# A change to a kernel

A Trainium2 kernel in Tile. Each change is traced through the code before it is run; then its result is given, and at the end why.

## The inputs

From the reference program:

~~~python
D_MODEL = 2048
BATCH = 1
SEQ = 256
DEPTH = 1
DEC_BATCH = 8
DEC_SEQ = 1
PAST_LEN = 1024
PAGE_SIZE = 128
N_HEADS = 16
N_KV_HEADS = 4
HEAD_DIM = 64
Q_PER_KV = N_HEADS // N_KV_HEADS
D_ATTN = N_HEADS * HEAD_DIM
D_KV = N_KV_HEADS * HEAD_DIM
WINDOW = 128
SSD_HEADS = 32
SSD_HEAD_DIM = 64
D_SSD = SSD_HEADS * SSD_HEAD_DIM
SSD_GROUPS = 4
HEADS_PER_GROUP = SSD_HEADS // SSD_GROUPS
D_STATE = 128
SSD_CONV = 4
SSD_CHUNK = 128
CONV_DIM = D_SSD + 2 * SSD_GROUPS * D_STATE
D_MIX = D_ATTN + D_SSD
IN_SPLITS = (D_ATTN, D_ATTN + D_KV, D_ATTN + 2 * D_KV, D_ATTN + 2 * D_KV + D_SSD,
             D_ATTN + 2 * D_KV + D_SSD + CONV_DIM)
D_IN = D_ATTN + 2 * D_KV + D_SSD + CONV_DIM + SSD_HEADS
N_MEM = 256
MEM_HEADS = 4
MEM_HEAD_DIM = 128
D_XATTN = MEM_HEADS * MEM_HEAD_DIM
D_FF = 11 * D_MODEL // 4
FFN_CONV = 3
EPS = 1e-6
kernel_name = 'hymba_swa_ssd_memxattn_convffn_step'
~~~

## The kernel

This version passes the check below. Parts that the changes do not touch are left out, as marked.

~~~python
from contextlib import ExitStack
import concourse.bass as bass
import concourse.tile as tile
from concourse import mybir
from concourse._compat import with_exitstack
F32 = mybir.dt.float32
F32R = mybir.dt.float32r
AF = mybir.ActivationFunctionType
ALU = mybir.AluOpType
AX = mybir.AxisListType
PSUM = bass.MemoryType.PSUM
D = 2048
KB = D // 128
TP, TS = 256, 8
T = TP + TS
EPS = 1e-6
DFF = 5632
FB = DFF // 128
NEG = -1e30
_PC = {}
def _cols():
    o = 0
    for name, n in (
        ("g_mix", KB), ("g_cross", KB), ("g_mem", KB), ("g_ffn", KB), ("g_ssd", KB), ("d_skip", KB),
        ("gq", 1), ("gk", 1), ("gcq", 1), ("gck", 1), ("sink_s", 1), ("sink_p", 16), ("a_bc", 32),
        ("cw", 4 * 24), ("cb", 24), ("fw", 3 * 88), ("fb", 88),
    ):
        _PC[name] = (o, o + n)
        o += n
    return o
NPC = _cols()
C_ID, C_ONE, C_BLK, C_TRI, C_HM, C_MASK, C_M4, C_SUM = 0, 128, 256, 384, 512, 640, 896, 900
NCST = 932
@with_exitstack
def hybrid_decoder_step_kernel(ctx: ExitStack, tc: tile.TileContext, I, O):
    nc = tc.nc
    V, S, P, PE = nc.vector, nc.scalar, nc.gpsimd, nc.tensor
    cpool = ctx.enter_context(tc.tile_pool(name="cpool", bufs=1))
    wpool = ctx.enter_context(tc.tile_pool(name="wpool", bufs=2))
    apool = ctx.enter_context(tc.tile_pool(name="apool", bufs=1))
    ps = ctx.enter_context(tc.tile_pool(name="ps", bufs=4, space=PSUM))
    banks = {"mm": 3, "s": 1, "t": 2, "x": 1, "y": 1}
    def psum(tag):
        return ps.tile([128, 512], F32, tag=tag, name=tag, bufs=banks[tag])
    def T3(pool, n, dt=F32, tag=None, name=None, bufs=None):
        return pool.tile([128, n, T], dt, tag=tag, name=name or tag, bufs=bufs)
    NPART, WBUFS = 1024, 4
    def raw_part(n=NPART):
        return wpool.tile([128, n], F32, tag="wraw", name="wraw", bufs=4)
    def weights(src, n=2048, into=None):
        out = []
        with tc.high_priority():
            for o in range(0, n, NPART):
# ... lines 54 to 58 left out
                else:
                    hi = wpool.tile([128, w], F32R, tag="whi", name="whi", bufs=WBUFS)
                    lo = wpool.tile([128, w], F32R, tag="wlo", name="wlo", bufs=WBUFS)
# ... lines 62 to 64 left out
        return out
    def split(hi, lo, x, g=None):
        if g is None:
            return S.copy(out=hi, in_=x), V.tensor_tensor(out=lo, in0=x, in1=hi.bitcast(F32), op=ALU.subtract)
        return (S.activation(out=hi, in_=x, func=AF.Copy, scale=g),
                V.scalar_tensor_tensor(out=lo, in0=x, scalar=g, in1=hi.bitcast(F32), op0=ALU.mult, op1=ALU.subtract))
    def mm3(out, wh, wl, xh, xl, start, stop):
        PE.matmul(out, wh, xh, start=start, stop=False)
        PE.matmul(out, wh, xl, start=False, stop=False)
        PE.matmul(out, wl, xh, start=False, stop=stop)
    def proj(units, acts, evac, n=T, nb=2, tag="mm"):
        outs = [psum(t) for t in (tag if isinstance(tag, list) else [tag] * nb)]
        for ui, (src, act) in enumerate(zip(units, acts)):
# ... lines 78 to 92 left out
    def quarters(name):
        return [T3(apool, 4, tag="R", name=f"{name}{i}", bufs=4) for i in range(4)]
    xT = quarters("xT")
    par = cpool.tile([128, NPC], F32, name="par")
    cst = cpool.tile([128, NCST], F32, name="cst")
    hcol = cpool.tile([32, 2], F32, name="hcol")
    wdt = T3(apool, 8, F32, "C", "wdt").rearrange("p a t -> p (a t)")[:, 0:512].rearrange("p (k c) -> p k c", c=32)
    w_in = I["w_in"]
    small = ctx.enter_context(tc.tile_pool(name="small", bufs=2))
    A = []
    for h in range(2):
        A.append((T3(apool, 8, F32R, "A", f"xh{h}", 4), T3(apool, 8, F32R, "A", f"xl{h}", 4)))
    def load_x(k, n):
        nc.sync.dma_start(out=xT[k // 4][:, k % 4:k % 4 + n, :], in_=I["xT"][:, k:k + n, :])
    def x_of(k):
        return xT[k // 4][:, k % 4, :], par[:, k:k + 1]
    def x_hi(k):
        x, g = x_of(k)
        return S.activation(out=A[k // 8][0][:, k % 8, :], in_=x, func=AF.Copy, scale=g)
    def x_lo(k):
        x, g = x_of(k)
        return V.scalar_tensor_tensor(out=A[k // 8][1][:, k % 8, :], in0=x, scalar=g, in1=A[k // 8][0][:, k % 8, :].bitcast(F32),
                                      op0=ALU.mult, op1=ALU.subtract)
    def unit_part(o=None):
        raw = raw_part()
        return (raw, *(wpool.tile([128, NPART], F32R, tag=t, name=t, bufs=WBUFS) for t in ("whi", "wlo")))
    pre = []
    def w_load(k, n, on=nc.sync):
        if k % 4 == 0:
            pre.append(unit_part())
        c = 256 * (k % 4)
        on.dma_start(out=pre[k // 4][0][:, c:c + 256 * n], in_=w_in[k // 8][:, 256 * (k % 8):256 * (k % 8 + n)])
    def w_piece(k, n):
        return (w[:, 256 * (k % 4):256 * (k % 4 + n)] for w in pre[k // 4])
    def w_hi(k, n):
        raw, hi, _ = w_piece(k, n)
        S.copy(out=hi, in_=raw)
    def w_lo(k, n):
        raw, hi, lo = w_piece(k, n)
        return V.tensor_tensor(out=lo, in0=raw, in1=hi.bitcast(F32), op=ALU.subtract)
    acc0 = small.tile([128, T], F32, tag="acc", bufs=1, name="acc0")
    table = small.tile([128, 1], F32, tag="r", bufs=2, name="table")
    dt_ps = psum("mm")
    first = [psum("t") for _ in range(2)]
    warm = psum("x")
    with tc.manual_schedule(engines={mybir.EngineType.SP, mybir.EngineType.PE, mybir.EngineType.Activation, mybir.EngineType.DVE}):
        V.memset(acc0, 0.0)
        load_x(0, 1)
        S.dma_start(out=par[:, 0:16], in_=I["par"][:, 0:16])
        w_load(0, 1, S)
        load_x(1, 1)
        w_load(1, 1, S)
        S.activation(out=table, in_=acc0[:, 0:1], func=AF.Copy)
        for _ in range(4):
            PE.matmul(warm[:, :T], acc0[:, 0:128], acc0, start=True, stop=True)
        for k in (2, 4, 6):
            load_x(k, 2)
            w_load(k, 2)
        for k in (0, 1):
            x_hi(k)
            raw, hi, _ = w_piece(k, 1)
            V.tensor_copy(out=hi, in_=raw)
            x_lo(k)
            w_lo(k, 1)
        for k in (2, 4, 6):
            x_hi(k)
            w_hi(k, 2)
            x_hi(k + 1)
            x_lo(k)
            w_lo(k, 2)
            x_lo(k + 1)
        w_load(8, 4)
# ... lines 165 to 170 left out
        for k in (8, 12):
            x_hi(k)
            w_hi(k, 4)
            for i in range(1, 4):
                x_hi(k + i)
            x_lo(k)
            w_lo(k, 4)
            for i in range(1, 4):
                x_lo(k + i)
        V.tensor_tensor(out=wdt, in0=wdt, in1=par[:, 0:16].unsqueeze(2).broadcast_to([128, KB, 32]), op=ALU.mult)
        for k in (16, 20):
            w_load(k, 4)
            w_hi(k, 4)
            wlast = w_lo(k, 4)
        nc.sync.dma_start(out=cst, in_=I["cst"])
        nc.sync.dma_start(out=par[:, 16:], in_=I["par"][:, 16:])
        nc.sync.dma_start(out=hcol, in_=I["hcol"])
        def first_k(k):
            wh, wl = (w.rearrange("p (k c) -> p k c", c=256)[:, k % 4, :] for w in pre[k // 4][1:])
            xh, xl = (a[:, k % 8, :] for a in A[k // 8])
            for i, (w, x) in enumerate(((wh, xh), (wh, xl), (wl, xh))):
                for m in range(2):
                    PE.matmul(first[m][:, :T], w[:, m * 128:(m + 1) * 128], x, start=k + i == 0, stop=k == KB - 1 and i == 2)
        def dt_round(r):
            for j in range(4):
                k = 4 * r + j
                PE.matmul(dt_ps[32 * j:32 * j + 32, :T], wdt[:, k, :], xT[k // 4][:, k % 4, :], start=r == 0, stop=r == 3)
        for k in range(KB):
            first_k(k)
# ... lines 200 to 202 left out
    def pc(name, i=0, n=1):
        o = _PC[name][0]
        return par[:, o + i:o + i + n]
    ident = cst[:, C_ID:C_ID + 128]
    ones = cst[:, C_ONE:C_ONE + 128]
    blk64 = cst[:, C_BLK:C_BLK + 128]
    tri = cst[:, C_TRI:C_TRI + 128]
    hm = cst[:, C_HM:C_HM + 128]
    maskb = cst[:, C_MASK:C_MASK + 256]
    eps = cpool.tile([128, 1], F32, name="eps")
    V.memset(eps, EPS)
    def tr(out, in_):
        k = in_.shape[0]
        PE.transpose(out, in_, cst[0:k, C_ID:C_ID + k])
    def rms(out, ss, n):
        S.activation(out=out, in_=ss, func=AF.Sqrt, bias=eps[0:out.shape[0]], scale=1.0 / n)
        V.reciprocal(out=out, in_=out)
    def sumsq(acc, x, first, w=T, on=P):
        if first:
            S.activation(out=acc, in_=x, func=AF.Square)
        else:
            sq = small.tile([128, T], F32, tag="sq", name="sq")
            S.activation(out=sq[:, :w], in_=x, func=AF.Square)
            on.tensor_tensor(out=acc, in0=acc, in1=sq[:, :w], op=ALU.add)
    def total(acc, n, name, w=T, pool=None):
        p = psum("y")
        PE.matmul(p[:, :w], ones, acc, start=True, stop=True)
        r = pool.tile([128, w], F32, name=name) if pool else small.tile([128, w], F32, tag="r", name=name, bufs=2)
        rms(r, p[:, :w], n)
        return r
    def col_rms(acc, name):
        p = psum("y")
        for c in range(2):
            PE.matmul(p[:, c:c + 1], acc[:, c * 128:c * 128 + 128], ones[:, 0:1], start=True, stop=True)
        t = cpool.tile([128, 2, 2], F32, name=name)
        rms(t[:, 0], p[:, 0:2], D)
        V.scalar_tensor_tensor(out=t[:, 1], in0=t[:, 0], scalar=1.0 / 128, in1=t[:, 0], op0=ALU.mult, op1=ALU.mult)
        return t
    cwh = pc("cw", 0, 120)
    V.tensor_scalar(out=cwh, in0=pc("cw", 0, 120), scalar1=0.5, scalar2=None, op0=ALU.mult)
    gq8 = cpool.tile([128, 1], F32, name="gq8")
    V.tensor_scalar(out=gq8, in0=pc("gq"), scalar1=0.125, scalar2=None, op0=ALU.mult)
    gssd = cpool.tile([128, KB], F32, name="gssd")
    V.tensor_scalar(out=gssd, in0=pc("g_ssd", 0, KB), scalar1=0.5, scalar2=None, op0=ALU.mult)
    gcq = cpool.tile([128, 1], F32, name="gcqs")
    V.tensor_scalar(out=gcq, in0=pc("gcq"), scalar1=128 ** -0.5, scalar2=None, op0=ALU.mult)
    sw = [T3(apool, 8, tag="B", name=f"sw{i}", bufs=4) for i in range(2)]
    with tc.issue_after(wlast.ins):
        for i in range(2):
            for j in range(2):
                S.activation(out=sw[i][:, 4 * j:4 * j + 4, :], in_=xT[2 * i + j], func=AF.Square)
            V.tensor_tensor(out=sw[i][:, 0:4, :], in0=sw[i][:, 0:4, :], in1=sw[i][:, 4:8, :], op=ALU.add)
    V.tensor_tensor(out=sw[0][:, 0:4, :], in0=sw[0][:, 0:4, :], in1=sw[1][:, 0:4, :], op=ALU.add)
    V.tensor_tensor(out=sw[0][:, 0:2, :], in0=sw[0][:, 0:2, :], in1=sw[0][:, 2:4, :], op=ALU.add)
    V.tensor_tensor(out=acc0, in0=sw[0][:, 0, :], in1=sw[0][:, 1, :], op=ALU.add)
    r0 = total(acc0, D, "r0")
    mix = ExitStack()
    mp = mix.enter_context(tc.tile_pool(name="mp", bufs=1))
    dram_la = tc.dram_tile([2, 32, 128], F32, name="dram_la")
    dram_ds = tc.dram_tile([32, 16], F32, name="dram_ds")
    dram_bc = tc.dram_tile([2, 32, 128], F32, name="dram_bc")
    t6 = apool.tile([32, 6, T], F32, tag="B", name="t6", bufs=4)
    t6n = iter(range(6))
    def t32(name):
        return t6[:, next(t6n), :]
    dtr = t32("dtr")
    with tc.high_priority():
        dt4 = small.tile([128, T], F32, tag="raw", name="dt4")
        V.tensor_tensor(out=dt4, in0=dt_ps[:, :T], in1=r0, op=ALU.mult)
    dt_sum = psum("x")
    PE.matmul(dt_sum[0:32, :T], cst[:, C_SUM:C_SUM + 32], dt4, start=True, stop=True)
    V.tensor_scalar(out=dtr, in0=dt_sum[0:32, :T], scalar1=hcol[:, 0:1], scalar2=None, op0=ALU.add)
    pair = [0]
    def in_pair(evac):
        i = pair[0]
        pair[0] += 1
        if i:
            proj([pre2 if i == 1 else w_in[2 * i], w_in[2 * i + 1]], A, evac, tag="t" if i > 13 and i % 2 else "mm")
        else:
            for m in range(2):
                with tc.high_priority():
                    evac(m, first[m][:, :T])
    cpast = apool.tile([128, 3, 24, 8], F32, tag="B", name="cpast", bufs=4)
    nc.sync.dma_start(out=cpast, in_=I["cpast"])
    kv = apool.tile([128, 2080], F32, tag="B", name="kv", bufs=4)
    kbd = kv[:, 0:1024].rearrange("p (a b c) -> p a b c", a=2, b=2)
    kn = kv[:, 1024:1552].rearrange("p (a t) -> p a t", a=2)
    vT = kv[:, 1552:2080].rearrange("p (a t) -> p a t", a=2)
    P.memset(kbd, 0.0)
    kcT = apool.tile([128, 16, 129], F32, tag="B", name="kcT", bufs=4)
    nc.sync.dma_start(out=kcT, in_=I["kcT"])
    vc = apool.tile([128, 16, 128], F32, tag="B", name="vc", bufs=4)
    nc.sync.dma_start(out=vc, in_=I["vc"])
    zz = apool.tile([128, 2, 4 * 136], F32, tag="B", name="zz", bufs=4)
    P.memset(zz, 0.0)
    zd = zz[:, :, 0:512].rearrange("p w (i c) -> p w i c", c=32)
    def zdiag(w, hs=slice(0, 128)):
        return zz[hs, w].rearrange("p (t x) -> p t x", x=136)[:, :, 0:128].rearrange("p t (j c) -> p t j c", c=32)
    qT = attn = T3(apool, 8, tag="C", name="attn")
    def headnorm(pm, r, gain, dst, red, n, w):
        raw = small.tile([128, T], F32, tag="raw", name="raw")
        with tc.high_priority():
            V.tensor_tensor(out=raw[:, :w], in0=pm, in1=r, op=ALU.mult)
        def side():
            sq = small.tile([128, T], F32, tag="sq", name="sq")
            S.activation(out=sq[:, :w], in_=raw[:, :w], func=AF.Square)
            p = psum("t")
            PE.matmul(p[:, :w], red, sq[:, :w], start=True, stop=True)
            rms(sq[:, :w], p[:, :w], n)
            V.scalar_tensor_tensor(out=dst, in0=raw[:, :w], scalar=gain, in1=sq[:, :w], op0=ALU.mult, op1=ALU.mult)
        return side
    def norm_pair(r, gain, dsts, red, n):
        sides = []
        in_pair(lambda m, pm: sides.append(headnorm(pm, r, gain, dsts[m], red, n, T)))
        for s in sides:
            s()
    norm_pair(r0, pc("gk"), [kn[:, m, :] for m in range(2)], blk64, 64)
    for pp in range(2):
        for h in range(2):
            hs = slice(64 * h, 64 * h + 64)
            S.activation(out=kbd[hs, pp, h, :], in_=kn[hs, pp, 0:TP], func=AF.Copy, scale=gq8[hs])
        V.tensor_copy(out=kcT[:, 8 * pp:8 * pp + 8, 128], in_=kn[:, pp, TP:T])
    nc.sync.dma_start(out=O["swa_k"], in_=kn[:, :, 128:256])
    nc.sync.dma_start(out=O["swa_ks"], in_=kcT)
    in_pair(lambda m, pm: V.tensor_tensor(out=vT[:, m, :], in0=pm, in1=r0, op=ALU.mult))
    nc.sync.dma_start(out=O["swa_v"], in_=vT[:, :, 128:])
    nc.sync.dma_start(out=O["swa_vs"], in_=vc)
    vn = mp.tile([128, 2, 2, 128], F32, name="vn")
    p = psum("y")
    for c in range(2):
        for pp in range(2):
            tr(p[:, (2 * c + pp) * 128:(2 * c + pp) * 128 + 128], vT[:, pp, c * 128:c * 128 + 128])
    S.copy(out=vn.rearrange("p a b c -> p (a b c)"), in_=p)
    ea = t32("ea")
    S.activation(out=ea, in_=dtr, func=AF.Abs)
    S.activation(out=ea, in_=ea, func=AF.Exp, scale=-1.0)
    s1 = t32("s1")
    V.tensor_scalar(out=s1, in0=ea, scalar1=2.0, scalar2=None, op0=ALU.add)
    V.reciprocal(out=s1, in_=s1)
    V.tensor_tensor(out=s1, in0=ea, in1=s1, op=ALU.mult)
    s2 = t32("s2")
    V.tensor_tensor(out=s2, in0=s1, in1=s1, op=ALU.mult)
    q = t32("q")
    V.tensor_scalar(out=q, in0=s2, scalar1=1.0 / 17, scalar2=None, op0=ALU.mult)
    for c in (15, 13, 11, 9, 7, 5, 3):
        V.scalar_tensor_tensor(out=q, in0=q, scalar=1.0 / c, in1=s2, op0=ALU.add, op1=ALU.mult)
    V.scalar_tensor_tensor(out=q, in0=q, scalar=1.0, in1=s1, op0=ALU.add, op1=ALU.mult)
    V.tensor_scalar(out=dtr, in0=dtr, scalar1=0.0, scalar2=None, op0=ALU.max)
    dtT = t32("dtT")
    V.scalar_tensor_tensor(out=dtT, in0=q, scalar=2.0, in1=dtr, op0=ALU.mult, op1=ALU.add)
    acol = mp.tile([32, 1], F32, name="acol")
    S.activation(out=acol, in_=hcol[:, 1:2], func=AF.Exp)
    V.tensor_scalar(out=acol, in0=acol, scalar1=-1.0, scalar2=None, op0=ALU.mult)
    abc = mp.tile([128, 32], F32, name="abc")
    S.activation(out=abc, in_=pc("a_bc", 0, 32), func=AF.Exp)
    V.tensor_scalar(out=abc, in0=abc, scalar1=-1.0, scalar2=None, op0=ALU.mult)
    dtn = mp.tile([128, 2, 32], F32, name="dtn")
    p = psum("x")
    for c in range(2):
        tr(p[:, c * 32:c * 32 + 32], dtT[:, c * 128:c * 128 + 128])
    V.tensor_copy(out=dtn, in_=p[:, :64].rearrange("p (c h) -> p c h", c=2))
    dtan = mp.tile([128, 2, 32], F32, name="dtan")
    V.tensor_tensor(out=dtan, in0=dtn, in1=abc.unsqueeze(1).broadcast_to([128, 2, 32]), op=ALU.mult)
    p = psum("x")
    dtan2 = dtan.rearrange("p c h -> p (c h)")
    PE.matmul(p[:, 0:64], tri, dtan2, start=True, stop=True)
    PE.matmul(p[:, 64:128], ones, dtan2, start=True, stop=True)
    for c in range(2):
        PE.matmul(p[0:32, 128 + c * 128:256 + c * 128], dtan[:, c, :], tri, start=True, stop=True)
    la = mp.tile([128, 64], F32, name="la")
    V.tensor_copy(out=la, in_=p[:, 0:64])
    de = mp.tile([128, 2, 32], F32, name="de")
    de2 = de.rearrange("p c h -> p (c h)")
    V.tensor_tensor(out=de2, in0=p[:, 64:128], in1=la, op=ALU.subtract)
    S.activation(out=de2, in_=de2, func=AF.Exp)
    V.tensor_tensor(out=de, in0=de, in1=dtn, op=ALU.mult)
    d1 = mp.tile([128, 32], F32, name="d1")
    S.activation(out=d1, in_=p[:, 96:128], func=AF.Exp)
    ring = []
    for i in range(3):
        u = mp.tile([128, 3 + T], F32, name=f"u{i}")
        P.memset(u[:, 0:3], 0.0)
        ring.append(u)
    ringn = [0]
    def next_u():
        ringn[0] += 1
        return ring[ringn[0] % 3]
    laT = next_u()[0:32, 3:259]
    V.tensor_copy(out=laT, in_=p[0:32, 128:384])
    nc.sync.dma_start(out=dram_la.rearrange("c h l -> h c l"), in_=laT.rearrange("p (c l) -> p c l", c=2))
    dsm = mp.tile([32, 2, 8], F32, name="dsm")
    V.tensor_copy(out=dsm[:, 0, :], in_=dtT[:, TP:T])
    S.activation(out=dsm[:, 1, :], in_=dtT[:, TP:T], func=AF.Exp, scale=acol)
    nc.sync.dma_start(out=dram_ds, in_=dsm.rearrange("p a b -> p (a b)"))
    ysam = mp.tile([128, KB, 8], F32, name="ysam")
    zsam = mp.tile([128, KB, 8], F32, name="zsam")
    dsb = cpool.tile([128, KB, 16], F32, name="dsb")
    xds = cpool.tile([128, KB, 8], F32, name="xds")
# ... lines 401 to 404 left out
    nsink = mp.tile([128, 16], F32, name="nsink")
    V.tensor_scalar(out=nsink, in0=pc("sink_p", 0, 16), scalar1=-1.0, scalar2=None, op0=ALU.mult)
    def attn_prompt(j, rq, nrq):
        pp = j // 4
        for c in range(2):
            nk = 128 * (c + 1)
            p = psum("s")
            s3 = p[:, 0:2 * nk].rearrange("p (h k) -> p h k", h=2)
            PE.matmul(s3, qT[:, j, c * 128:c * 128 + 128], kbd[:, pp, :, 0:nk], start=True, stop=True)
            e = mp.tile([128, 2, 256], F32, tag="h0", name="pe", bufs=3)
            ev = e[:, :, 0:nk]
            V.tensor_tensor(out=ev, in0=s3, in1=maskb[:, 256 - nk:256].unsqueeze(1).broadcast_to([128, 2, nk]), op=ALU.add)
            st = mp.tile([128, 8], F32, tag="st", name="st", bufs=4)
            mx, den, es = st[:, 0:2], st[:, 2:4], st[:, 4:6]
            V.tensor_reduce(out=mx, in_=ev, op=ALU.max, axis=AX.X)
            V.tensor_tensor(out=mx, in0=mx, in1=nrq[:, c, :], op=ALU.mult)
            V.tensor_tensor(out=mx, in0=mx, in1=nsink[:, 2 * j:2 * j + 2], op=ALU.min)
            V.tensor_tensor(out=es, in0=mx, in1=pc("sink_p", 2 * j, 2), op=ALU.add)
            S.activation(out=es, in_=es, func=AF.Exp)
            for h in range(2):
                S.activation(out=e[:, h, 0:nk], in_=e[:, h, 0:nk], func=AF.Exp, scale=rq[:, c, h:h + 1], bias=mx[:, h:h + 1],
                             accum_out=den[:, h:h + 1])
            V.tensor_tensor(out=den, in0=den, in1=es, op=ALU.add)
            V.reciprocal(out=den, in_=den)
            for h in range(2):
                V.tensor_scalar(out=e[:, h, 0:nk], in0=e[:, h, 0:nk], scalar1=den[:, h:h + 1], scalar2=None, op0=ALU.mult)
            p = psum("t")
            nb = c + 1
            for h in range(2):
                for kb in range(nb):
                    tr(p[:, (h * nb + kb) * 128:(h * nb + kb) * 128 + 128], e[:, h, kb * 128:kb * 128 + 128])
            pt = mp.tile([128, 4, 128], F32, tag="bc", name="pt", bufs=2)
            S.copy(out=pt[:, 0:2 * nb, :], in_=p[:, 0:2 * nk].rearrange("p (a q) -> p a q", q=128))
            o = psum("t")
            for h in range(2):
                for kb in range(nb):
                    PE.matmul(o[64 * h:64 * h + 64, 0:128], vn[:, kb, pp, 64 * h:64 * h + 64], pt[:, h * nb + kb, :],
                              start=kb == 0, stop=kb == nb - 1)
            marks["attn"] = S.copy(out=attn[:, j, c * 128:c * 128 + 128], in_=o[:, 0:128])
    marks = {}
    pq = psum("s")
    for jj in range(4):
        in_pair(lambda m, pm: V.tensor_tensor(out=qT[:, 2 * jj + m, :], in0=pm, in1=r0, op=ALU.mult))
        for j in (2 * jj, 2 * jj + 1):
            sq = small.tile([128, T], F32, tag="sq", name="sq")
            S.activation(out=sq[:, :TP], in_=qT[:, j, :TP], func=AF.Square)
            for c in range(2):
                PE.matmul(pq[:, 4 * j + 2 * c:4 * j + 2 * c + 2], sq[:, c * 128:c * 128 + 128], blk64[:, 0:128:64], start=True, stop=True)
    cpc = mp.tile([128, 24, 8], F32, name="cpc")
    ctmp = mp.tile([128, 2, TP], F32, tag="c", name="ctmp", bufs=2).rearrange("p a b -> p (a b)")[:, :192].rearrange("p (a b) -> p a b", b=8)
    def cwb(i):
        return cwh[:, i * 24:i * 24 + 24].unsqueeze(2).broadcast_to([128, 24, 8])
    V.tensor_tensor(out=cpc, in0=cpast[:, 0], in1=cwb(0), op=ALU.mult)
    for i in (1, 2):
        V.tensor_tensor(out=ctmp, in0=cpast[:, i], in1=cwb(i), op=ALU.mult)
        V.tensor_tensor(out=cpc, in0=cpc, in1=ctmp, op=ALU.add)
    V.tensor_tensor(out=cpc, in0=cpc, in1=cwb(4), op=ALU.add)
    rqs = mp.tile([128, 8, 2, 2], F32, name="rqs")
    rms(rqs.rearrange("p j c h -> p (j c h)"), pq[:, 0:32], 64)
    nrqs = mp.tile([128, 8, 2, 2], F32, name="nrqs")
    V.tensor_scalar(out=nrqs, in0=rqs, scalar1=-1.0, scalar2=None, op0=ALU.mult)
    for j in range(8):
        attn_prompt(j, rqs[:, j], nrqs[:, j])
    def attn_sample():
        qs = qT[:, :, TP:T]
        sq = mp.tile([128, 8, 8], F32, name="qs_sq")
        S.activation(out=sq, in_=qs, func=AF.Square)
        p = psum("t")
        PE.matmul(p[:, 0:64], blk64, sq.rearrange("p j b -> p (j b)"), start=True, stop=True)
        sq2 = sq.rearrange("p j b -> p (j b)")
        rms(sq2, p[:, 0:64], 64)
        V.scalar_tensor_tensor(out=sq, in0=qs, scalar=gq8, in1=sq, op0=ALU.mult, op1=ALU.mult)
        for h in range(2):
            hs = slice(64 * h, 64 * h + 64)
            for pp in range(2):
                V.tensor_copy(out=zdiag(0, hs)[:, 2 * pp:2 * pp + 2, :, 4 * h:4 * h + 4],
                              in_=sq[hs, 4 * pp:4 * pp + 4, :].rearrange("p g (q j) -> p q j g", j=4))
        p = psum("s")
        for t in range(4):
            for j in range(4):
                i = 4 * t + j
                PE.matmul(p[32 * j:32 * j + 32, 0:129], zd[:, 0, i, :], kcT[:, i, :], start=t == 0, stop=t == 3)
        sk = pc("sink_s")
        st = mp.tile([128, 8], F32, name="sts")
        mx, den, es = st[:, 0:1], st[:, 1:2], st[:, 2:3]
        V.tensor_reduce(out=mx, in_=p[:, 0:129], op=ALU.max, axis=AX.X)
        V.tensor_tensor(out=mx, in0=mx, in1=sk, op=ALU.max)
        V.tensor_scalar(out=mx, in0=mx, scalar1=-1.0, scalar2=None, op0=ALU.mult)
        S.activation(out=es, in_=sk, func=AF.Exp, bias=mx)
        e = mp.tile([128, 129], F32, tag="h0", name="es_e", bufs=3)
        S.activation(out=e, in_=p[:, 0:129], func=AF.Exp, bias=mx, accum_out=den)
        V.tensor_tensor(out=den, in0=den, in1=es, op=ALU.add)
        V.reciprocal(out=den, in_=den)
        V.tensor_scalar(out=e, in0=e, scalar1=den, scalar2=None, op0=ALU.mult)
        p = psum("t")
        tr(p[:, 0:128], e[:, 0:128])
        V.tensor_copy(out=zdiag(1)[:, :, :, 0:8], in_=p[:, 0:128].rearrange("p (j t c) -> p t j c", j=4, c=8))
        dg = mp.tile([128, 128], F32, tag="h0", name="dgs", bufs=3)
        V.tensor_scalar(out=dg, in0=ident, scalar1=e[:, 128:129], scalar2=None, op0=ALU.mult)
        o = psum("s")
        for t in range(4):
            for j in range(4):
                i = 4 * t + j
                PE.matmul(o[32 * j:32 * j + 32, 0:128], zd[:, 1, i, :], vc[:, i, :], start=t == 0, stop=t == 3)
        os_ = mp.tile([128, 128], F32, tag="bc", name="oss", bufs=2)
        S.copy(out=os_, in_=o[:, 0:128])
        o = psum("t")
        tr(o[:, 0:128], os_)
        PE.matmul(o[:, 128:256], hm, dg, start=True, stop=True)
        t = mp.tile([128, 2, 8, 8], F32, tag="bc", name="tso", bufs=2)
        for pp in range(2):
            V.tensor_tensor(out=t[:, pp].rearrange("p (q j) c -> p q j c", j=4),
                            in0=o[:, 128:256].rearrange("p (j a q c) -> p a q j c", j=4, a=2, q=2)[:, pp],
                            in1=vT[:, pp, TP:T].rearrange("p (q j) -> p q j", j=4).unsqueeze(3).broadcast_to([128, 2, 4, 8]), op=ALU.mult)
        t2 = t.rearrange("p a (q j) c -> p (a q) j c", j=4)
        V.tensor_tensor(out=t2, in0=t2, in1=o[:, 0:128].rearrange("p (j a c) -> p a j c", j=4, c=8), op=ALU.add)
        for pp in range(2):
            for h in range(2):
                hs = slice(64 * h, 64 * h + 64)
                V.tensor_copy(out=attn[hs, 4 * pp:4 * pp + 4, TP:T],
                              in_=t[hs, pp, :, 4 * h:4 * h + 4].rearrange("p b g -> p g b"))
    attn_sample()
    cnew = mp.tile([128, 24, 11], F32, name="cnew")
    def conv_blk(bi, pm):
        u = next_u()
        V.tensor_tensor(out=u[:, 3:], in0=pm, in1=r0, op=ALU.mult)
        return u
    def conv_side(b0, us, dst):
        c = mp.tile([128, 2, TP], F32, tag="c", name="c", bufs=2)
        for m, u in enumerate(us):
            bi = b0 + m
            V.tensor_copy(out=cnew[:, bi, :], in_=u[:, TP:])
            w = [cwh[:, i * 24 + bi:i * 24 + bi + 1] for i in range(4)]
            S.activation(out=c[:, m, :], in_=u[:, 0:TP], func=AF.Identity, scale=w[0], bias=cwh[:, 96 + bi:97 + bi])
            for i in range(1, 4):
                V.scalar_tensor_tensor(out=c[:, m, :], in0=u[:, i:i + TP], scalar=w[i], in1=c[:, m, :], op0=ALU.mult, op1=ALU.add)
        S.activation(out=dst, in_=c, func=AF.Tanh)
        V.scalar_tensor_tensor(out=dst, in0=dst, scalar=1.0, in1=c, op0=ALU.add, op1=ALU.mult)
    def conv_sample(b0, dst):
        c = mp.tile([128, 4, 8], F32, tag="csm", name="csm", bufs=1)
        V.tensor_tensor(out=c, in0=cnew[:, b0:b0 + 4, 3:11], in1=cwh[:, 72 + b0:76 + b0].unsqueeze(2).broadcast_to([128, 4, 8]), op=ALU.mult)
        V.tensor_tensor(out=c, in0=c, in1=cpc[:, b0:b0 + 4, :], op=ALU.add)
        th = mp.tile([128, 4, 8], F32, tag="tsm", name="tsm", bufs=1)
        S.activation(out=th, in_=c, func=AF.Tanh)
        V.scalar_tensor_tensor(out=dst, in0=th, scalar=1.0, in1=c, op0=ALU.add, op1=ALU.mult)
    BT = T3(mp, 4, tag="BT")
    CT = T3(mp, 4, tag="CT")
    def conv_pair(b0, dst):
        us = []
        in_pair(lambda m, pm: us.append(conv_blk(b0 + m, pm)))
        conv_side(b0, us, dst)
# ... lines 556 to 561 left out
    Bn = mp.tile([128, 2, 4, 128], F32, name="Bn")
# ... lines 563 to 566 left out
        S.copy(out=Bn[:, c, :, :], in_=p.rearrange("p (g n) -> p g n", g=4))
    for w, XT in enumerate((BT, CT)):
        p = psum("x")
        bcs = mp.tile([128, 32], F32, tag="bcs", name="bcs", bufs=2)
        V.tensor_copy(out=bcs.rearrange("p (g b) -> p g b", g=4), in_=XT[:, :, TP:T])
        tr(p[0:32, 0:128], bcs)
        bcr = mp.tile([32, 128], F32, tag="bcr", name="bcr", bufs=1)
        V.tensor_copy(out=bcr, in_=p[0:32, 0:128])
        nc.sync.dma_start(out=dram_bc[w], in_=bcr)
    xs = quarters("xs")
    def ssd_prompt(g):
        hs = slice(8 * g, 8 * g + 8)
        hp = mp.tile([128, 512], F32, tag="hp", name="hp", bufs=1)
        for c in range(2):
# ... lines 581 to 586 left out
            for hh in range(2):
                e = mp.tile([128, 4, 128], F32, tag="e", name="e", bufs=3)
# ... lines 589 to 599 left out
            xdt = mp.tile([128, 8, 64], F32, tag="xdt", name="xdt", bufs=2)
            V.tensor_tensor(out=xdt, in0=p.rearrange("p (h q) -> p h q", h=8),
                            in1=dtn[:, c, hs].unsqueeze(2).broadcast_to([128, 8, 64]), op=ALU.mult)
            xw = mp.tile([128, 8, 64], F32, tag="bc", name="xw", bufs=2)
# ... lines 604 to 613 left out
            if c == 1:
# ... lines 615 to 617 left out
                ti = mp.tile([128, 4, 128], F32, tag="bc", name="ti", bufs=2)
# ... lines 619 to 632 left out
    cbp = mp.tile([128, 32], F32, name="cbp")
    V.tensor_tensor(out=cbp.rearrange("p (g b) -> p g b", g=4), in0=BT[:, :, TP:T], in1=CT[:, :, TP:T], op=ALU.mult)
    p = psum("x")
    PE.matmul(p[:, 0:32], ones, cbp, start=True, stop=True)
    cbs = mp.tile([128, 4, 8], F32, name="cbs")
    V.tensor_copy(out=cbs.rearrange("p g b -> p (g b)"), in_=p[:, 0:32])
    ych = mp.tile([128, KB, 8], F32, name="ych")
    def ssd_sample(g):
        for q in range(2):
            rows = slice(4 * q, 4 * q + 4)
            cb = mp.tile([128, 4, 128], F32, tag="cb", name="cb", bufs=1)
            nc.gpsimd.dma_start(out=cb, in_=dram_bc[1][8 * g + 4 * q:8 * g + 4 * q + 4, :].partition_broadcast(128))
            for i in range(4):
                h0 = mp.tile([128, 4, 128], F32, tag="h0", name="h0", bufs=3)
                nc.gpsimd.dma_start(out=h0, in_=I["h0"][4 * g + i][:, rows, :])
                V.tensor_tensor(out=h0, in0=h0, in1=cb, op=ALU.mult)
                V.tensor_reduce(out=ych[:, 4 * g + i, rows], in_=h0, op=ALU.add, axis=AX.X)
    def conv_group(g):
        for i in (0, 2):
            conv_pair(4 * g + i, xs[g][:, i:i + 2, :TP])
        gs = slice(4 * g, 4 * g + 4)
        x = ysam[:, gs, :]
        conv_sample(4 * g, x)
        V.tensor_tensor(out=xds[:, gs, :], in0=x, in1=dsb[:, gs, 0:8], op=ALU.mult)
        V.tensor_tensor(out=x, in0=x, in1=pc("d_skip", 4 * g, 4).unsqueeze(2).broadcast_to([128, 4, 8]), op=ALU.mult)
    Y = [(T3(apool, 8, F32R, "B", f"yh{h}", 4), T3(apool, 8, F32R, "B", f"yl{h}", 4)) for h in range(2)]
    accy = small.tile([128, T], F32, tag="acc", bufs=1, name="accy")
    def z_pair(i):
        zs = []
        def ev(m, pm):
            z = next_u()[:, 3:]
            V.tensor_tensor(out=z, in0=pm, in1=r0, op=ALU.mult)
            V.tensor_copy(out=zsam[:, 2 * i + m, :], in_=z[:, TP:])
            zs.append(z[:, :TP])
        in_pair(ev)
        for m in range(2):
# ... lines 669 to 671 left out
            th = small.tile([128, T], F32, tag="raw", name="th")[:, :TP]
# ... lines 673 to 677 left out
    def gate_sample():
        t = mp.tile([128, 2, TP], F32, tag="c", name="ts1", bufs=2).rearrange("p a b -> p (a b)")[:, :8 * KB].rearrange("p (k b) -> p k b", b=8)
        V.tensor_tensor(out=ych, in0=ych, in1=dsb[:, :, 8:16], op=ALU.mult)
        V.tensor_tensor(out=ysam, in0=ysam, in1=ych, op=ALU.add)
        V.tensor_tensor(out=t.rearrange("p (g i) b -> p g i b", g=4), in0=xds.rearrange("p (g i) b -> p g i b", g=4),
                        in1=cbs.unsqueeze(2).broadcast_to([128, 4, 4, 8]), op=ALU.mult)
        V.tensor_tensor(out=ysam, in0=ysam, in1=t, op=ALU.add)
        V.tensor_tensor(out=ysam, in0=ysam, in1=zsam, op=ALU.mult)
        S.activation(out=zsam, in_=zsam, func=AF.Tanh, scale=0.5)
        V.scalar_tensor_tensor(out=ysam, in0=zsam, scalar=1.0, in1=ysam, op0=ALU.add, op1=ALU.mult)
        V.tensor_tensor(out=t, in0=ysam, in1=ysam, op=ALU.mult)
        V.tensor_reduce(out=accy[:, TP:], in_=t.rearrange("p k b -> p b k"), op=ALU.add, axis=AX.X)
        V.tensor_tensor(out=ysam, in0=ysam, in1=gssd.unsqueeze(2).broadcast_to([128, KB, 8]), op=ALU.mult)
# ... lines 691 to 693 left out
    def res_load():
        r = T3(apool, 4, tag="R", name=f"res{len(res)}", bufs=4)
        nc.sync.dma_start(out=r, in_=I["xT"][:, 4 * len(res):4 * len(res) + 4, :])
        res.append(r)
# ... lines 698 to 717 left out
    AT = (T3(apool, 8, F32R, "A", "ath", 4), T3(apool, 8, F32R, "A", "atl", 4))
# ... lines 719 to 723 left out
        def ev(m, pm, i=i):
            k = 2 * i + m
            x = res[k // 4][:, k % 4, :]
            V.tensor_tensor(out=x, in0=pm, in1=x, op=ALU.add)
# ... lines 728 to 735 left out
    xp = cr.enter_context(tc.tile_pool(name="xp", bufs=1))
    mraw = []
    for h in range(4):
        mr = xp.tile([128, 4, TP], F32, tag="mr", name="mraw", bufs=5)
        nc.sync.dma_start(out=mr, in_=I["memT"][:, 4 * h:4 * h + 4, :])
        mraw.append(mr)
    mh = [T3(apool, 8, F32R, "C", "mh0"), xp.tile([128, 8, TP], F32R, name="mh1")]
    ml = []
    accm = xp.tile([128, 512], F32, tag="e", name="accm", bufs=2)[:, :TP]
    def wide(name):
        return xp.tile([128, 4 * T], F32, tag="kt", name=name, bufs=4)
    sl = [wide("msq")[:, 0:4 * TP].rearrange("p (k t) -> p k t", k=4) for _ in range(3)]
    def fold(acc, w):
        V.tensor_tensor(out=w[:, 0:2, :], in0=w[:, 0:2, :], in1=w[:, 2:4, :], op=ALU.add)
        V.tensor_tensor(out=acc, in0=w[:, 0, :], in1=w[:, 1, :], op=ALU.add)
    def memory_sum(h):
        S.activation(out=sl[h % 3], in_=mraw[h], func=AF.Square)
        if h:
            V.tensor_tensor(out=sl[1], in0=sl[1], in1=sl[2 if h == 2 else 0], op=ALU.add)
        if h == 3:
            fold(accm, sl[1])
    sx = wide("xsq").rearrange("p (k t) -> p k t", k=4)
    def x1_sum(c):
        w = sx if c == 0 else wide("xsq").rearrange("p (k t) -> p k t", k=4)
        S.activation(out=w, in_=res[c], func=AF.Square)
        if c:
            V.tensor_tensor(out=sx, in0=sx, in1=w, op=ALU.add)
        if c == 3:
            fold(accx, sx)
    def memory_parts(k):
        if k % 4 == 0:
            ml.append(xp.tile([128, 4, TP], F32R, tag="mr", name="ml", bufs=5))
        split(*mem_hl(k), mraw[k // 4][:, k % 4, :], pc("g_mem", k))
    def mem_hl(k):
        return mh[k // 8][:, k % 8, :TP], ml[k // 4][:, k % 4, :]
    X1 = [(T3(apool, 8, F32R, "A", f"x1h{h}", 4), T3(apool, 8, F32R, "A", f"x1l{h}", 4)) for h in range(2)]
    accx = small.tile([128, T], F32, tag="acc", bufs=1, name="accx")
    for i in range(8):
        def ev(m, pm, i=i):
            k = 2 * i + m
            x = res[k // 4][:, k % 4, :]
            t = small.tile([128, T], F32, tag="raw", name="raw")
            V.tensor_tensor(out=t, in0=pm, in1=ry, op=ALU.mult)
            V.tensor_tensor(out=x, in0=t, in1=x, op=ALU.add)
            marks["x1"] = split(X1[k // 8][0][:, k % 8, :], X1[k // 8][1][:, k % 8, :], x, pc("g_cross", k))
# ... lines 781 to 792 left out
    def flat(name):
        return T3(apool, 8, tag="B", name=name, bufs=4).rearrange("p a t -> p (a t)")
# ... lines 795 to 799 left out
    qsp = xp.tile([128, 4, 32], F32, name="qsp")
    qq = xp.tile([128, 4, 32], F32, name="qq")
    qz = pp1[:, 1024:2056]
    pz = xp.tile([128, 2, 8, 32], F32, name="pz")
    for t in (qsp, qq, qz, pz):
        V.memset(t, 0.0)
    def head_rms(sqs, rc):
        p = psum("y")
        t = xp.tile([128, 2, 2], F32, tag="hr", name="hr", bufs=4)
        for c in range(2):
            for m in range(2):
                PE.matmul(p[:, 2 * c + m:2 * c + m + 1], sqs[m][:, c * 128:c * 128 + 128], ones[:, 0:1], start=True, stop=True)
            S.activation(out=t[:, c, :], in_=p[:, 2 * c:2 * c + 2], func=AF.Sqrt, bias=eps, scale=rc[:, 1, c:c + 1])
        V.reciprocal(out=t, in_=t)
        return t
    def q_pair(i):
        sqs = []
        def ev(m, pm):
            S.activation(out=qx[:, 2 * i + m, :], in_=pm[:, :TP], func=AF.Copy, scale=gcq)
            S.activation(out=qsp[:, 2 * i + m, 0:8], in_=pm[:, TP:], func=AF.Copy, scale=gcq)
            sq = small.tile([128, T], F32, tag="sq", name="sq")
            S.activation(out=sq, in_=pm, func=AF.Square)
            sqs.append(sq)
        proj([I["w_cq"][2 * i], I["w_cq"][2 * i + 1]], X1, ev)
        ms = slice(2 * i, 2 * i + 2)
        V.tensor_copy(out=qz.rearrange("p (b x) -> p b x", x=129)[:, :, 64 * i:64 * i + 64:32], in_=qsp[:, ms, 0:8].rearrange("p m b -> p b m"))
# ... lines 826 to 828 left out
        V.tensor_tensor(out=t, in0=t, in1=r1c[:, 0].unsqueeze(2).broadcast_to([128, 2, 2]), op=ALU.mult)
        return t
    def k_pair(i):
        sqs, raws = [], []
        def ev(m, pm):
            raw = small.tile([128, T], F32, tag="raw", name="raw")
            S.activation(out=raw[:, :TP], in_=pm, func=AF.Copy, scale=pc("gck"))
            raws.append(raw)
            sq = small.tile([128, T], F32, tag="sq", name="sq")
            S.activation(out=sq[:, :TP], in_=pm, func=AF.Square)
            sqs.append(sq)
        proj([I["w_ck"][2 * i], I["w_ck"][2 * i + 1]], [mem_hl, mem_hl], ev, n=TP)
        f = head_rms(sqs, rmc)
        for m in range(2):
            p = psum("t")
            for c in range(2):
                dg = xp.tile([128, 128], F32, tag="dg", name="dg", bufs=2)
# ... lines 846 to 848 left out
    def sample_probs():
# ... lines 850 to 858 left out
        st = xp.tile([128, 4], F32, name="sst")
# ... lines 860 to 865 left out
        e = xp.tile([128, 512], F32, tag="e", name="es", bufs=2)[:, 0:256]
# ... lines 867 to 876 left out
    def sample_out():
# ... lines 878 to 883 left out
        rs = xp.tile([128, 128], F32, tag="dg", name="rs", bufs=2)
# ... lines 885 to 894 left out
    def probs(h, f):
# ... lines 896 to 899 left out
        st = xp.tile([128, 4], F32, tag="st", name="st", bufs=4)
# ... lines 901 to 903 left out
        e = xp.tile([128, 512], F32, tag="e", name="e", bufs=2)
# ... lines 905 to 929 left out
    def out_head(h):
        pt = pts[h // 2][:, h % 2]
        o = psum("s" if h % 2 else "y")
        for kb in range(2):
            PE.matmul(o[:, 0:256], vx[:, kb, h * 128:h * 128 + 128], pt[:, kb, :], start=kb == 0, stop=kb == 1)
        S.copy(out=OH[:, h, :TP], in_=o[:, 0:256])
        V.tensor_tensor(out=OL[:, h, :TP], in0=o[:, 0:256], in1=OH[:, h, :TP].bitcast(F32), op=ALU.subtract)
    k_pair(0)
    r1c = col_rms(accx, "r1c")
    ax4 = xp.tile([128, 4, 32], F32, name="ax4")
# ... lines 940 to 943 left out
    r1s = cpool.tile([128, 2], F32, name="r1s")
# ... lines 945 to 953 left out
    OHL = T3(apool, 8, F32R, "A", "ohl", 4)
    OH, OL = OHL[:, 0:4, :], OHL[:, 4:8, :]
# ... lines 956 to 973 left out
    accx2 = small.tile([128, T], F32, tag="acc", bufs=1, name="accx2")
    def x2_ev(k, pm):
        x = res[k // 4][:, k % 4, :]
        V.tensor_tensor(out=x, in0=pm, in1=x, op=ALU.add)
        split(X2[k // 8][0][:, k % 8, :], X2[k // 8][1][:, k % 8, :], x, pc("g_ffn", k))
# ... lines 979 to 1003 left out
    fp = ctx.enter_context(tc.tile_pool(name="fp", bufs=1))
    fpast = fp.tile([128, 2, 88, 8], F32, name="fpast")
    nc.sync.dma_start(out=fpast, in_=I["fpast"])
    fnew = fp.tile([128, 88, 10], F32, name="fnew")
    fpc = fp.tile([128, 88, 8], F32, name="fpc")
    ftmp = fp.tile([128, 88, 8], F32, name="ftmp")
    bbs = {}
    hns = {}
    def new_state(k, q):
        g = k // 4
        if q == 0:
            if k % 4 == 0:
                bbs[g] = fp.tile([128, 8, 128], F32, tag="bb", name="bb", bufs=2)
                nc.sync.dma_start(out=bbs[g], in_=dram_bc[0][8 * g:8 * g + 8, :].partition_broadcast(128))
            hns[k] = fp.tile([128, 8, 128], F32, tag="hs", name="hn", bufs=3)
# ... lines 1019 to 1026 left out
    def past():
        def wb(i):
            return pc("fw", i * 88, 88).unsqueeze(2).broadcast_to([128, 88, 8])
        P.tensor_tensor(out=fpc, in0=fpast[:, 0], in1=wb(0), op=ALU.mult)
        P.tensor_tensor(out=ftmp, in0=fpast[:, 1], in1=wb(1), op=ALU.mult)
        P.tensor_tensor(out=fpc, in0=fpc, in1=ftmp, op=ALU.add)
        P.tensor_tensor(out=fpc, in0=fpc, in1=pc("fb", 0, 88).unsqueeze(2).broadcast_to([128, 88, 8]), op=ALU.add)
# ... lines 1034 to 1036 left out
    def up(g):
        H = (T3(apool, 8, F32R, "A", f"hh{g}", 4), T3(apool, 8, F32R, "A", f"hl{g}", 4))
        n = len(groups[g])
        for ii, i in enumerate(groups[g]):
            us = []
            def ev(m, pm, i=i):
                bi = i + FB * m
                u = fp.tile([128, 2 + T], F32, tag="u", name="u", bufs=4)
                P.memset(u[:, 0:2], 0.0)
                ffn["ev"] = V.tensor_tensor(out=u[:, 2:], in0=pm, in1=r2, op=ALU.mult)
                us.append(u)
# ... lines 1048 to 1051 left out
            for m in range(2):
# ... lines 1053 to 1055 left out
                c = fp.tile([128, TP], F32, tag="c", name="c", bufs=4)
# ... lines 1057 to 1069 left out
        for m in range(2):
            bi = b0 + FB * m
            t = fp.tile([128, 8, 8], F32, tag="sc", name="sc", bufs=4)[:, 0:n, :]
# ... lines 1073 to 1085 left out
            def ev(m, pm, b0=b0):
                k = b0 + m
                x = res[k // 4][:, k % 4, :]
                V.tensor_tensor(out=x, in0=pm, in1=x, op=ALU.add)
                if last:
                    nc.sync.dma_start(out=O["y"][:, k, :], in_=x)
# ... lines 1092 to 1101 left out
_OUTS = [
# ... lines 1103 to 1125 left out
    def feat(a):
        return f(a.T.reshape(-1, 128, a.shape[0]).transpose(1, 0, 2))
    def units(w, kb, c):
        k, n = w.shape
        u = w.reshape(k // (128 * kb), kb, 128, n // c, c).transpose(3, 0, 2, 1, 4)
        return f(u.reshape(n // c * (k // (128 * kb)), 128, kb * c))
    def col(a):
        return a.reshape(-1, 128).T
# ... lines 1134 to 1185 left out
    def tok(a):
        return f(a.transpose(2, 1, 0).reshape(a.shape[2], -1))
# ... lines 1188 to 1209 left out
def build(shapes):
    import concourse.bacc as bacc
    nc = bacc.Bacc("TRN2", target_bir_lowering=False, num_devices=1)
    ins = {n: nc.dram_tensor(f"in_{n}_dram", s, dt, kind="ExternalInput").ap() for n, (s, dt) in shapes.items()}
    outs = {n: nc.dram_tensor(f"out_{n}_dram", s, F32, kind="ExternalOutput").ap() for n, s in _OUTS}
    with tile.TileContext(nc, schedule_with_timeline_sim=True) as tc:
        hybrid_decoder_step_kernel(tc, ins, outs)
    return nc
def kernel(**inputs):
    import numpy as np
    from concourse.bass_utils import run_bass_kernel_spmd
    arrays = _pack(np, inputs)
    nc = build({n: (a.shape, mybir.dt.from_np(a.dtype)) for n, a in arrays.items()})
    r = run_bass_kernel_spmd(nc, [{f"in_{n}_dram": a for n, a in arrays.items()}], core_ids=[0])
    return _unpack(np, {n: r.results[0][f"out_{n}_dram"] for n, _ in _OUTS})
~~~

## The check

Each version is built for the chip and then run in the instruction-level simulator with its race detector on. The run must end, and the outputs must be finite and agree with the reference within bounds. A version can fail by a data race, a semaphore race, a deadlock, NaN or inf, wrong values, a read of memory that it has not written, or a refusal by the build. The simulator fills memory that was never written with NaN and refuses most reads of bytes that still belong to an earlier tile. Tile gives a tile its slot at its first write; tiles of one tag take their slots in the order in which the code first writes them, while other ready work may be reordered; a deadlock over slots is found when the kernel is built. The race detector takes semaphore waits and drains, with what follows from them, as order. Queue order serves between TensorE's matmuls and transposes, except in the row-tile case below; on another engine it does not order a compute instruction's write after an earlier compute instruction's read, whatever the distance. It also counts as data races, when nothing orders them, two engines on one PSUM bank and 32-partition quadrant, reads included; two matmuls from different row tiles of one tiling mode into one bank and quadrant; and two Pool instructions in which different Q7 cores both read or both write the same 16 partitions, the cores being counted from each operand's start partition. A wait on an engine's compute instruction covers its earlier compute instructions. Most reads of SBUF or PSUM bytes last written under another tensor's name are refused, padding included.

## Change 1, to the kernel above

~~~diff
--- before.py
+++ after.py
@@ -126,7 +126,7 @@
         return (w[:, 256 * (k % 4):256 * (k % 4 + n)] for w in pre[k // 4])
     def w_hi(k, n):
         raw, hi, _ = w_piece(k, n)
-        S.copy(out=hi, in_=raw)
+        return S.copy(out=hi, in_=raw)
     def w_lo(k, n):
         raw, hi, lo = w_piece(k, n)
         return V.tensor_tensor(out=lo, in0=raw, in1=hi.bitcast(F32), op=ALU.subtract)
@@ -180,8 +180,7 @@
         V.tensor_tensor(out=wdt, in0=wdt, in1=par[:, 0:16].unsqueeze(2).broadcast_to([128, KB, 32]), op=ALU.mult)
         for k in (16, 20):
             w_load(k, 4)
-            w_hi(k, 4)
-            wlast = w_lo(k, 4)
+            wlast = w_hi(k, 4), w_lo(k, 4)
         nc.sync.dma_start(out=cst, in_=I["cst"])
         nc.sync.dma_start(out=par[:, 16:], in_=I["par"][:, 16:])
         nc.sync.dma_start(out=hcol, in_=I["hcol"])
@@ -247,7 +246,7 @@
     gcq = cpool.tile([128, 1], F32, name="gcqs")
     V.tensor_scalar(out=gcq, in0=pc("gcq"), scalar1=128 ** -0.5, scalar2=None, op0=ALU.mult)
     sw = [T3(apool, 8, tag="B", name=f"sw{i}", bufs=4) for i in range(2)]
-    with tc.issue_after(wlast.ins):
+    with tc.issue_after(wlast[0].ins), tc.issue_after(wlast[1].ins):
         for i in range(2):
             for j in range(2):
                 S.activation(out=sw[i][:, 4 * j:4 * j + 4, :], in_=xT[2 * i + j], func=AF.Square)
@@ -255,7 +254,9 @@
     V.tensor_tensor(out=sw[0][:, 0:4, :], in0=sw[0][:, 0:4, :], in1=sw[1][:, 0:4, :], op=ALU.add)
     V.tensor_tensor(out=sw[0][:, 0:2, :], in0=sw[0][:, 0:2, :], in1=sw[0][:, 2:4, :], op=ALU.add)
     V.tensor_tensor(out=acc0, in0=sw[0][:, 0, :], in1=sw[0][:, 1, :], op=ALU.add)
-    r0 = total(acc0, D, "r0")
+    S.activation(out=table, in_=sw[1][:, 7, 0:1], func=AF.Sqrt)
+    with tc.high_priority():
+        r0 = total(acc0, D, "r0")
     mix = ExitStack()
     mp = mix.enter_context(tc.tile_pool(name="mp", bufs=1))
     dram_la = tc.dram_tile([2, 32, 128], F32, name="dram_la")
@@ -267,11 +268,8 @@
         return t6[:, next(t6n), :]
     dtr = t32("dtr")
     with tc.high_priority():
-        dt4 = small.tile([128, T], F32, tag="raw", name="dt4")
+        dt4 = apool.tile([128, T], F32, tag="R", name="dt4", bufs=4)
         V.tensor_tensor(out=dt4, in0=dt_ps[:, :T], in1=r0, op=ALU.mult)
-    dt_sum = psum("x")
-    PE.matmul(dt_sum[0:32, :T], cst[:, C_SUM:C_SUM + 32], dt4, start=True, stop=True)
-    V.tensor_scalar(out=dtr, in0=dt_sum[0:32, :T], scalar1=hcol[:, 0:1], scalar2=None, op0=ALU.add)
     pair = [0]
     def in_pair(evac):
         i = pair[0]
@@ -333,6 +331,9 @@
         for pp in range(2):
             tr(p[:, (2 * c + pp) * 128:(2 * c + pp) * 128 + 128], vT[:, pp, c * 128:c * 128 + 128])
     S.copy(out=vn.rearrange("p a b c -> p (a b c)"), in_=p)
+    dt_sum = psum("x")
+    PE.matmul(dt_sum[0:32, :T], cst[:, C_SUM:C_SUM + 32], dt4, start=True, stop=True)
+    V.tensor_scalar(out=dtr, in0=dt_sum[0:32, :T], scalar1=hcol[:, 0:1], scalar2=None, op0=ALU.add)
     ea = t32("ea")
     S.activation(out=ea, in_=dtr, func=AF.Abs)
     S.activation(out=ea, in_=ea, func=AF.Exp, scale=-1.0)
@@ -379,14 +380,14 @@
     d1 = mp.tile([128, 32], F32, name="d1")
     S.activation(out=d1, in_=p[:, 96:128], func=AF.Exp)
     ring = []
-    for i in range(3):
+    for i in range(4):
         u = mp.tile([128, 3 + T], F32, name=f"u{i}")
         P.memset(u[:, 0:3], 0.0)
         ring.append(u)
     ringn = [0]
     def next_u():
         ringn[0] += 1
-        return ring[ringn[0] % 3]
+        return ring[ringn[0] % 4]
     laT = next_u()[0:32, 3:259]
     V.tensor_copy(out=laT, in_=p[0:32, 128:384])
     nc.sync.dma_start(out=dram_la.rearrange("c h l -> h c l"), in_=laT.rearrange("p (c l) -> p c l", c=2))
@@ -442,14 +443,19 @@
                               start=kb == 0, stop=kb == nb - 1)
             marks["attn"] = S.copy(out=attn[:, j, c * 128:c * 128 + 128], in_=o[:, 0:128])
     marks = {}
-    pq = psum("s")
+    qsq = [T3(apool, 4, tag="R", name=f"qsq{i}", bufs=4) for i in range(2)]
+    nw = zz[:, :, 512:544]
+    for d in range(2):
+        for h in range(2):
+            P.memset(nw[64 * h:64 * h + 64, d, 2 * d + h:2 * d + h + 1], 1.0)
     for jj in range(4):
         in_pair(lambda m, pm: V.tensor_tensor(out=qT[:, 2 * jj + m, :], in0=pm, in1=r0, op=ALU.mult))
         for j in (2 * jj, 2 * jj + 1):
-            sq = small.tile([128, T], F32, tag="sq", name="sq")
-            S.activation(out=sq[:, :TP], in_=qT[:, j, :TP], func=AF.Square)
-            for c in range(2):
-                PE.matmul(pq[:, 4 * j + 2 * c:4 * j + 2 * c + 2], sq[:, c * 128:c * 128 + 128], blk64[:, 0:128:64], start=True, stop=True)
+            S.activation(out=qsq[j // 4][:, j % 4, :TP], in_=qT[:, j, :TP], func=AF.Square)
+    pq = psum("s")
+    for d in range(2):
+        for j in range(4):
+            PE.matmul(pq[32 * j:32 * j + 32, 0:TP], nw[:, d, :], qsq[d][:, j, :TP], start=d == 0, stop=d == 1)
     cpc = mp.tile([128, 24, 8], F32, name="cpc")
     ctmp = mp.tile([128, 2, TP], F32, tag="c", name="ctmp", bufs=2).rearrange("p a b -> p (a b)")[:, :192].rearrange("p (a b) -> p a b", b=8)
     def cwb(i):
@@ -459,12 +465,19 @@
         V.tensor_tensor(out=ctmp, in0=cpast[:, i], in1=cwb(i), op=ALU.mult)
         V.tensor_tensor(out=cpc, in0=cpc, in1=ctmp, op=ALU.add)
     V.tensor_tensor(out=cpc, in0=cpc, in1=cwb(4), op=ALU.add)
-    rqs = mp.tile([128, 8, 2, 2], F32, name="rqs")
-    rms(rqs.rearrange("p j c h -> p (j c h)"), pq[:, 0:32], 64)
-    nrqs = mp.tile([128, 8, 2, 2], F32, name="nrqs")
+    qn = small.tile([128, T], F32, tag="raw", name="qn")[:, :TP]
+    V.tensor_copy(out=qn, in_=pq[:, 0:TP])
+    pq = psum("x")
+    for c in range(2):
+        tr(pq[:, c * 128:c * 128 + 128], qn[:, c * 128:c * 128 + 128])
+    rqs = mp.tile([128, 2, 4, 4], F32, name="rqs")
+    S.activation(out=rqs, in_=pq[:, 0:256].rearrange("p (c j x) -> p c j x", c=2, j=4)[:, :, :, 0:4], func=AF.Sqrt, bias=eps, scale=1.0 / 64)
+    V.reciprocal(out=rqs, in_=rqs)
+    nrqs = mp.tile([128, 2, 4, 4], F32, name="nrqs")
     V.tensor_scalar(out=nrqs, in0=rqs, scalar1=-1.0, scalar2=None, op0=ALU.mult)
     for j in range(8):
-        attn_prompt(j, rqs[:, j], nrqs[:, j])
+        d = 2 * (j // 4)
+        attn_prompt(j, rqs[:, :, j % 4, d:d + 2], nrqs[:, :, j % 4, d:d + 2])
     def attn_sample():
         qs = qT[:, :, TP:T]
         sq = mp.tile([128, 8, 8], F32, name="qs_sq")
~~~

### Trace

1. Inventory, in the diff's order.
 - `w_hi` returns its copy, and `wlast` becomes a pair (ScalarE copy, VectorE subtract).
 - Two nested `issue_after` blocks surround the squares into `sw`.
 - A Sqrt is written into `table`, and `total(acc0, ...)` goes under high priority.
 - `dt4` moves from `small` tag "raw" to `apool` tag "R".
 - The `dt_sum` block (PSUM tag "x", the write of `dtr`) moves from before the first pair to after the `vn` copy.
 - `ring` grows from 3 tiles to 4.
 - `qsq` (two tiles, tag "R") and `nw` (columns 512 to 543 of `zz`) are new. The `pq` sums become 32-row matmuls, copied to `qn` (tag "raw") and transposed into a new `psum("x")`.
 - `rqs` and `nrqs` become [128, 2, 4, 4], indexed by `j % 4` and `d`.

2. `wlast = w_hi(k, 4), w_lo(k, 4)` evaluates left to right, so the copy still precedes the subtract that reads `hi`. Each `issue_after` orders only instructions on its own engine: the four squares behind the ScalarE copy and the adds behind the VectorE subtract. Both targets are earlier in the trace, so these edges by themselves make no cycle.

3. The new `table` write reads `sw[1][:, 7, 0:1]`. The j=1 square of i=1 wrote rows 4 to 7, and the fold writes only rows 0 to 3. The value is a square, so Sqrt is finite. `table` holds one "r" slot and `r0` takes the other of 2. High priority on `total` alters order only; its operands `acc0`, `ones` and `eps` are tracked.

4. Tag "R": xT0 to xT3 fill 4 slots, then `dt4`, `qsq0`, `qsq1`, `xs0`... Does `dt4` wait on something that waits on it? It needs xT0 released, whose readers are `x_hi`, `x_lo`, `dt_round` and the first square. None needs `dt4`. `qsq0` and `qsq1` take the slots of xT1 and xT2 likewise. Closed for these.

5. `nw` overlaps the view `zdiag`, whose t=3 block spans columns 408 to 535. Could `zdiag` writes spoil `nw`? The slices written are c in 0 to 7, so the highest column is 408 + 96 + 7 = 511. `nw` starts at 512 and its bytes are zeroed by `P.memset(zz, 0.0)`. The 1.0 entries land at column 2d+h of half h. Closed.

6. Values of `pq`: d=0 fills rows 32j+0 and 32j+1 for head pair j; d=1 adds rows 32j+2 and 32j+3 for pair 4+j. Each j is its own 32-partition quadrant, so a `start` clears only its own bits, as the Trainium skill's PSUM page states for zero regions. All 128 rows are written, the spare ones with zeros. Transposed, column c*128 + 32j + x gives `rqs[:, c, j, x]`, and `rqs[:, :, j % 4, d:d + 2]` with d = 2*(j // 4) selects the right two heads. Index checks at j=0, 5 and 7 agree.

7. `ring` of 4: `next_u` and the memset loop both use 4, so every tile has its left pad zeroed. The fourth tile's data is 267*4 = 1068 bytes per partition in `mp`, before padding; the total is not formed here.

8. Moved block, first the bank. Tag "x" has one buffer. Its order is now warm, `dt_sum`, `p` (dtn), `p` (la), then the new `pq`. The new `pq` can be written only after `dt_sum` has been read by `V.tensor_scalar(out=dtr, ...)`, and after the two `p` tiles, which need `dtT`.

9. Moved block, second the destination. `dtr` is row 0 of `t6`, an `apool` tile of tag "B" with 4 buffers. `t32("dtr")` only slices it; a slot comes at the first write. Formerly that write came directly after `sw`. First-write order before the change: sw0, sw1, t6, cpast, kv, kcT, vc, zz. There `vc` and `zz` took the slots of `t6` and `cpast` when they were released, and neither release needed `vc` or `zz`.

10. Order after the change: `cpast` (DMA), `kv` (`P.memset(kbd, 0.0)`), `kcT` (DMA), `vc` (DMA) and `zz` (memset) all stand in the code before the new place of the `dtr` write. So: sw0 s0, sw1 s1, cpast s2, kv s3, then kcT and vc in s0 and s1. `zz` waits for a slot; `cpast` can supply s2 once `cpc` has read it, and `cpc` needs only `cpast` and `cwh`. Then `t6` is eighth and needs one of kv, kcT, vc, zz to be released.

11. What releases those four?
 - `kv`: its `vT` is read in `attn_sample`.
 - `kcT`: read by `PE.matmul(p[32 * j:32 * j + 32, 0:129], zd[:, 0, i, :], kcT[:, i, :], ...)` in `attn_sample`.
 - `vc`: read by the second matmul group there.
 - `zz`: read by both groups.
 So `t6` waits for `attn_sample`.

12. Could `attn_sample` run ahead of the rest? It reads no `rqs`, so by data alone it could. Its score tile is `psum("s")`, a tag with one buffer, and the eight `attn_prompt` calls write their "s" tiles first. Each evacuates into `e` (tag "h0", 3 buffers); `e` is released only after `S.activation(..., scale=rq[:, c, h:h + 1], ...)` and the later transposes. There are 16 such tiles, so after three the "h0" slots are full and the "s" bank cannot be emptied. Progress needs `rqs`.

13. `rqs` is read from the new `pq = psum("x")`, which by step 8 needs `dt_sum` read into `dtr`. That write needs a slot for `t6`, which by step 11 needs `attn_sample`, which by step 12 needs `attn_prompt` and `rqs`. The cycle is closed: t6 → attn_sample → attn_prompt → rqs → pq on "x" → dt_sum → t6. Reordering of other work does not open it, since every link is a slot order within one tag or a data dependence.

14. Remaining place: `qn` takes a "raw" slot of 2 after the `headnorm` tiles, whose readers do not need it. The left-out lines 401 to 404 stand after the `dtr` write and cannot give `t6` an earlier first write.

15. Weighing: indices, values and new operands hold. The slot cycle over tag "B", tied through the single "x" bank, does not depend on the schedule and is met while the kernel is being built. The forecast is a deadlock over slots.

Verdict before the run: it deadlocks (chance of passing: 7 in 100).

### Result

The version deadlocked.

~~~text
DeadlockException: Deadlock detected!
Tile t6_335 (needed by I-498, InstTensorScalarPtr from kernel.py::336) is waiting for a slot of tag 'B' of pool 'apool' (bufs=4); all of that tag's slots are held by kcT_342, kv_340, vc_344, zz_346.
Tile s_1209 (needed by I-1210, InstMatmult from kernel.py::414) is waiting for a slot of tag 's' (without tag= or offset=, a tile's tag is its name) of pool 'ps' (bufs=1); all of that tag's slots are held by s_1180.
Tile pe_1182 (needed by I-1183, InstTensorTensor from kernel.py::417) is waiting for a slot of tag 'h0' of pool 'mp' (bufs=3); all of that tag's slots are held by pe_1103, pe_1128, pe_1157.
Tile c_2336 (needed by I-2338, InstActivation from kernel.py::551) is waiting for a slot of tag 'c' (without tag= or offset=, a tile's tag is its name) of pool 'mp' (bufs=2); all of that tag's slots are held by c_1870, c_2150.
Tile mm_2494 (needed by I-2508, InstMatmult from kernel.py::72) is waiting for a slot of tag 'mm' (without tag= or offset=, a tile's tag is its name) of pool 'ps' (bufs=3); all of that tag's slots are held by mm_1747, mm_2027, mm_2350.
Tile whi_2635 (needed by I-2637, InstTensorCopy from kernel.py::62) is waiting for a slot of tag 'whi' (without tag= or offset=, a tile's tag is its name) of pool 'wpool' (bufs=4); all of that tag's slots are held by whi_2498, whi_2504, whi_2558, whi_2564.
Tile wraw_2880 (needed by I-2881, InstDMACopy from kernel.py::56) is waiting for a slot of tag 'wraw' (without tag= or offset=, a tile's tag is its name) of pool 'wpool' (bufs=4); all of that tag's slots are held by wraw_2633, wraw_2639, wraw_2693, wraw_2699.
If the tiles on a line above must be live at the same time, raise bufs= for their tag or give some of them another tag.
  line 1235, in kernel: nc = build({n: (a.shape, mybir.dt.from_np(a.dtype)) for n, a in arrays.items()})
  line 1228, in build: with tile.TileContext(nc, schedule_with_timeline_sim=True) as tc:
~~~

## Trying a fix

Steps 9 to 13 found this: `t6_335`, needed by I-498, waits for tag 'B' (4 slots), held by `kcT_342`, `kv_340`, `vc_344`, `zz_346`; the waits of `s_1209` on `s_1180` and of `pe_1182` on 'h0' are step 12. A repair can supply an early first write of `t6`.

~~~diff
--- before.py
+++ after.py
@@ -268,4 +268,5 @@
         return t6[:, next(t6n), :]
     dtr = t32("dtr")
+    P.memset(dtr, 0.0)
     with tc.high_priority():
         dt4 = apool.tile([128, T], F32, tag="R", name="dt4", bufs=4)
@@ -448,5 +449,5 @@
     for d in range(2):
         for h in range(2):
-            P.memset(nw[64 * h:64 * h + 64, d, 2 * d + h:2 * d + h + 1], 1.0)
+            V.memset(nw[64 * h:64 * h + 64, d, 2 * d + h:2 * d + h + 1], 1.0)
     for jj in range(4):
         in_pair(lambda m, pm: V.tensor_tensor(out=qT[:, 2 * jj + m, :], in0=pm, in1=r0, op=ALU.mult))
~~~

The memset restores the order sw0, sw1, t6, cpast, kv, kcT, vc, zz and leaves the late `dt_sum` block in place. `vc` and `zz` then need only `t6` and `cpast` released, which need neither. Pool's `nw` memset from partition 64 would put other Q7 cores on bytes that `P.memset(zz, 0.0)` wrote; here VectorE writes them instead. The uncounted space of the fourth `ring` tile remains a risk; a pass is likely. Chance of passing: 84 in 100.

The patched version passed the check.

The run confirms that the early write of `dtr` cures the deadlock over slots; the patched version was not run on a chip. No part of the change is given up: `dt_sum` stays late, at the price of one more memset and of a slot that `t6` holds from early on. The second edit is not tested apart from the first. With cores counted from the operand's start partition, the Pool memset of `nw` from partition 64 puts core 0 on partitions 64 to 79, which core 4 wrote in `P.memset(zz, 0.0)`. That would be a race if nothing ordered the two, but Tile adds a wait between these overlapping writes to `zz`; with the memset on VectorE the pair of Pool writes is gone. A separate tag for `t6` is another place to mend, its space uncounted.

## Why change 1 failed

The rule that decides is the Tile behaviour stated with the check: a tile gets its slot at its first write, and tiles of one tag are first written in code order, so `t32("dtr")`, which only slices, reserves nothing. Before the change the `dtr` write stood ahead of the first writes of `cpast`, `kv`, `kcT`, `vc` and `zz`. `t6` was third in its tag, and its release needed neither `vc` nor `zz`.

On a chip. The build stops while the instructions are being ordered, so no program exists and nothing reaches a chip.

The trace in hindsight. The decisive work is steps 9 to 13, with step 8 supplying the link through the single "x" bank; these steps hold. Recounted: 3 + 264 = 267 floats, 1068 bytes; column 408 + 96 + 7 = 511; 8 calls of 2 tiles, 16. The remark on the left-out lines 401 to 404 uses only their position after the `dtr` write, so it is no guess. The failing run settled the slot doubt. The patched version passed with outputs that agree with the reference within bounds, which bears out the values argued in step 6 for the new `pq` and `rqs`, and the space that step 7 left open suffices. Step 5 closes the question of columns alone: no step counts the Q7 cores that write `nw` from partition 64.

To carry over. When a change moves a tile's first write later, recount the first-write order of its tag, and ask whether the tiles now ahead of it can be released without anything that the moved write feeds, counting the waits for slots of other tags, in SBUF and PSUM alike.
